# Across-partition turn: full-width 32x32 vector transposes and a round trip through DRAM in place of sixteen block transposes

A Trainium2 kernel in Tile, reviewed for correctness before it was run.

## The reference

~~~python
import math
import jax, jax.numpy as jnp
from jax import lax
import numpy as np
D_MODEL = 2048
BATCH = 1
SEQ = 256
DEPTH = 1
M_HEADS = 8
M_QK_DIM = 128
M_V_DIM = 256
M_CHUNK = 64
CONV_K = 4
M_QK = M_HEADS * M_QK_DIM
M_V = M_HEADS * M_V_DIM
D_HEADS = 8
D_QK_DIM = 128
D_V_DIM = 2 * D_QK_DIM
D_Q = D_HEADS * 2 * D_QK_DIM
D_V = D_HEADS * D_V_DIM
Q_BLOCK = 128
D_FF = -(-8 * D_MODEL // 768) * 256
EPS = 1e-6
IN_SIZES = (M_QK, M_QK, M_V, M_V, M_HEADS, M_HEADS, D_Q, D_Q, D_V, D_MODEL, D_MODEL)
N_IN = sum(IN_SIZES)
kernel_name = "hybrid_mlstm_diffattn_gated_block"
def rmsnorm(x, w):
    xf = x.astype(jnp.float32)
    y = xf * lax.rsqrt(jnp.mean(xf * xf, axis=-1, keepdims=True) + EPS)
    return (y * w.astype(jnp.float32)).astype(x.dtype)
def head_rmsnorm(x, w):
    B, S, H, d = x.shape
    xf = x.astype(jnp.float32)
    y = xf * lax.rsqrt(jnp.mean(xf * xf, axis=-1, keepdims=True) + EPS)
    return y.reshape(B, S, H * d) * w.astype(jnp.float32)
def split_in(proj):
    outs, off = [], 0
    for n in IN_SIZES:
        outs.append(proj[..., off:off + n])
        off += n
    return outs
def causal_dwconv(u, w, b):
    C = u.shape[-1]
    y = lax.conv_general_dilated(u, w[:, None, :].astype(u.dtype), window_strides=(1,),
                                 padding=[(CONV_K - 1, 0)],
                                 dimension_numbers=('NWC', 'WIO', 'NWC'),
                                 feature_group_count=C)
    return y + b.astype(u.dtype)
def mlstm_chunkwise(q, k, v, ig, lf):
    B, S, H, dk = q.shape
    dv = v.shape[-1]
    nc = S // M_CHUNK
    def chunks(t):
        t = t.reshape((B, nc, M_CHUNK) + t.shape[2:])
        return t.transpose((1, 0, 3, 2) + tuple(range(4, t.ndim)))
    tril = jnp.tril(jnp.ones((M_CHUNK, M_CHUNK), dtype=bool))
    def step(carry, xs):
        C, n, m = carry
        qc, kc, vc, igc, lfc = xs
        b = jnp.cumsum(lfc, axis=-1)
        log_d = jnp.where(tril, b[..., :, None] - b[..., None, :] + igc[..., None, :], -jnp.inf)
        log_inter = b + m[..., None]
        m_row = jnp.maximum(log_inter, jnp.max(log_d, axis=-1))
        dmat = jnp.exp(log_d - m_row[..., None])
        inter = jnp.exp(log_inter - m_row)
        s = jnp.einsum('bhld,bhsd->bhls', qc, kc) * dmat
        num = jnp.einsum('bhls,bhsv->bhlv', s, vc) + inter[..., None] * jnp.einsum('bhvd,bhld->bhlv', C, qc)
        den = jnp.sum(s, axis=-1) + inter * jnp.einsum('bhd,bhld->bhl', n, qc)
        h = num / jnp.maximum(jnp.abs(den), jnp.exp(-m_row))[..., None]
        bL = b[..., -1]
        log_w = bL[..., None] - b + igc
        m_new = jnp.maximum(bL + m, jnp.max(log_w, axis=-1))
        w = jnp.exp(log_w - m_new[..., None])
        decay = jnp.exp(bL + m - m_new)
        C_new = decay[..., None, None] * C + jnp.einsum('bhl,bhlv,bhld->bhvd', w, vc, kc)
        n_new = decay[..., None] * n + jnp.einsum('bhl,bhld->bhd', w, kc)
        return (C_new, n_new, m_new), h
    init = (jnp.zeros((B, H, dv, dk), jnp.float32), jnp.zeros((B, H, dk), jnp.float32),
            jnp.zeros((B, H), jnp.float32))
    _, hs = lax.scan(step, init, (chunks(q), chunks(k), chunks(v), chunks(ig), chunks(lf)))
    return hs.transpose(1, 0, 3, 2, 4).reshape(B, S, H, dv)
def diff_attention(q, k, v, lam):
    B, S, H, _, d = q.shape
    dv = v.shape[-1]
    nb = S // Q_BLOCK
    kt = k.transpose(0, 2, 3, 1, 4)
    vt = v.transpose(0, 2, 1, 3)
    qb = (q * (d ** -0.5)).reshape(B, nb, Q_BLOCK, H, 2, d).transpose(1, 0, 3, 4, 2, 5)
    kpos = jnp.arange(S)
    def block(args):
        qblk, start = args
        s = jnp.einsum('bhcqd,bhckd->bhcqk', qblk, kt).astype(jnp.float32)
        qpos = start + jnp.arange(Q_BLOCK)
        mask = kpos[None, :] <= qpos[:, None]
        p = jax.nn.softmax(jnp.where(mask, s, -jnp.inf), axis=-1)
        a = p[:, :, 0] - lam * p[:, :, 1]
        return jnp.einsum('bhqk,bhkv->bhqv', a.astype(v.dtype), vt)
    out = lax.map(block, (qb, jnp.arange(nb, dtype=jnp.int32) * Q_BLOCK))
    return out.transpose(1, 0, 3, 2, 4).reshape(B, S, H, dv)
def hybrid_mixer(h, w_in, conv_w, conv_b, b_ig, b_fg, m_norm_w, lq1, lk1, lq2, lk2,
                 d_norm_w, w_bm, w_bd, w_out, lam_init):
    B, S, _ = h.shape
    proj = h @ w_in
    mq, mk, mv, mo, mi, mf, dq, dk, dv, gm, gd = split_in(proj)
    qk = jax.nn.silu(causal_dwconv(jnp.concatenate([mq, mk], axis=-1), conv_w, conv_b))
    q = qk[..., :M_QK].reshape(B, S, M_HEADS, M_QK_DIM).astype(jnp.float32)
    k = qk[..., M_QK:].reshape(B, S, M_HEADS, M_QK_DIM).astype(jnp.float32) * (M_QK_DIM ** -0.5)
    v = mv.reshape(B, S, M_HEADS, M_V_DIM).astype(jnp.float32)
    ig = (mi + b_ig).astype(jnp.float32)
    lf = jax.nn.log_sigmoid((mf + b_fg).astype(jnp.float32))
    hm = mlstm_chunkwise(q, k, v, ig, lf)
    hm = jax.nn.sigmoid(mo) * head_rmsnorm(hm, m_norm_w).astype(h.dtype)
    lam = (jnp.exp(jnp.sum(lq1.astype(jnp.float32) * lk1.astype(jnp.float32)))
           - jnp.exp(jnp.sum(lq2.astype(jnp.float32) * lk2.astype(jnp.float32))) + lam_init)
    hd = diff_attention(dq.reshape(B, S, D_HEADS, 2, D_QK_DIM), dk.reshape(B, S, D_HEADS, 2, D_QK_DIM),
                        dv.reshape(B, S, D_HEADS, D_V_DIM), lam)
    hd = (head_rmsnorm(hd, d_norm_w) * (1.0 - lam_init)).astype(h.dtype)
    y = jax.nn.sigmoid(gm) * (hm @ w_bm) + jax.nn.sigmoid(gd) * (hd @ w_bd)
    return y @ w_out
def swiglu(h, w_gate, w_up, w_down):
    return (jax.nn.silu(h @ w_gate) * (h @ w_up)) @ w_down
def setup_inputs(seed: int = 0) -> dict:
    key = jax.random.key(seed)
    ks = jax.random.split(key, 24)
    nrm = lambda k, shape, s: jax.random.normal(k, shape, jnp.float32) * s
    L = DEPTH
    f_bias = jnp.linspace(3.0, 6.0, M_HEADS, dtype=jnp.float32)[None, :] + nrm(ks[6], (L, M_HEADS), 0.1)
    return {
        "x": nrm(ks[0], (BATCH, SEQ, D_MODEL), 1.0),
        "attn_norm_w": 1.0 + nrm(ks[1], (L, D_MODEL), 0.02),
        "w_in": nrm(ks[2], (L, D_MODEL, N_IN), D_MODEL ** -0.5),
        "conv_w": nrm(ks[3], (L, CONV_K, 2 * M_QK), CONV_K ** -0.5),
        "conv_b": nrm(ks[4], (L, 2 * M_QK), 0.01),
        "b_igate": nrm(ks[5], (L, M_HEADS), 0.1),
        "b_fgate": f_bias,
        "mlstm_norm_w": 1.0 + nrm(ks[7], (L, M_V), 0.02),
        "lambda_q1": nrm(ks[8], (L, D_QK_DIM), 0.1),
        "lambda_k1": nrm(ks[9], (L, D_QK_DIM), 0.1),
        "lambda_q2": nrm(ks[10], (L, D_QK_DIM), 0.1),
        "lambda_k2": nrm(ks[11], (L, D_QK_DIM), 0.1),
        "diff_norm_w": 1.0 + nrm(ks[12], (L, D_V), 0.02),
        "w_branch_m": nrm(ks[13], (L, M_V, D_MODEL), M_V ** -0.5),
        "w_branch_d": nrm(ks[14], (L, D_V, D_MODEL), D_V ** -0.5),
        "w_out": nrm(ks[15], (L, D_MODEL, D_MODEL), D_MODEL ** -0.5),
        "ffn_norm_w": 1.0 + nrm(ks[16], (L, D_MODEL), 0.02),
        "w_ffn_gate": nrm(ks[17], (L, D_MODEL, D_FF), D_MODEL ** -0.5),
        "w_ffn_up": nrm(ks[18], (L, D_MODEL, D_FF), D_MODEL ** -0.5),
        "w_ffn_down": nrm(ks[19], (L, D_FF, D_MODEL), D_FF ** -0.5),
        "final_norm_w": 1.0 + nrm(ks[20], (D_MODEL,), 0.02),
    }
def reference(x, attn_norm_w, w_in, conv_w, conv_b, b_igate, b_fgate, mlstm_norm_w,
              lambda_q1, lambda_k1, lambda_q2, lambda_k2, diff_norm_w, w_branch_m, w_branch_d,
              w_out, ffn_norm_w, w_ffn_gate, w_ffn_up, w_ffn_down, final_norm_w):
    for l in range(DEPTH):
        lam_init = 0.8 - 0.6 * math.exp(-0.3 * l)
        h = rmsnorm(x, attn_norm_w[l])
        x = x + hybrid_mixer(h, w_in[l], conv_w[l], conv_b[l], b_igate[l], b_fgate[l], mlstm_norm_w[l],
                             lambda_q1[l], lambda_k1[l], lambda_q2[l], lambda_k2[l], diff_norm_w[l],
                             w_branch_m[l], w_branch_d[l], w_out[l], lam_init)
        h = rmsnorm(x, ffn_norm_w[l])
        x = x + swiglu(h, w_ffn_gate[l], w_ffn_up[l], w_ffn_down[l])
    return rmsnorm(x, final_norm_w)
_drawn_inputs = setup_inputs
def setup_inputs(seed=0):
    import zlib
    import numpy as np
    out = dict(_drawn_inputs(seed))
    spreads = {}
    factors = {'attn_norm_w': 2.947,
     'conv_b': 62.071,
     'b_igate': 200.0,
     'mlstm_norm_w': 81.374,
     'lambda_k1': 2.859,
     'diff_norm_w': 64.996,
     'ffn_norm_w': 12.69,
     'final_norm_w': 23.781}
    for name, (base, spread) in spreads.items():
        noise = np.random.default_rng([zlib.crc32(name.encode()), seed]).standard_normal(out[name].shape)
        drawn = base * np.exp(spread * noise) if base else spread * noise
        out[name] = __import__('jax').numpy.asarray(drawn.astype(out[name].dtype))
    for name, factor in factors.items():
        out[name] = (out[name] * factor).astype(out[name].dtype)
    return out
~~~

## The kernel before

This version passed the check below.

Parts that the change does not touch are left out, as marked.

~~~python
import math
import concourse.bass as bass
import concourse.tile as tile
from concourse import mybir
from concourse._compat import with_exitstack
from concourse.masks import make_identity
F32 = mybir.dt.float32
F32R = mybir.dt.float32r
I32 = mybir.dt.int32
AF = mybir.ActivationFunctionType
ALU = mybir.AluOpType
AX = mybir.AxisListType
P = 128
S = 256
TT = S // P
D = 2048
NK = D // P
NH = 8
DK = 128
DV = 256
DFF = 5632
CONV_K = 4
EPS = 1e-6
LAM_INIT = 0.8 - 0.6 * math.exp(-0.3 * 0)
NEG = -1.0e30
OFF_MQ, OFF_MK, OFF_MV, OFF_MO = 0, 1024, 2048, 4096
OFF_MI = 6144
OFF_DQ, OFF_DK, OFF_DV = 6160, 8208, 10256
OFF_GM, OFF_GD = 12304, 14352
N_C4 = 25
N_T2 = 9
AHEAD = 4
ORDER = (
    "mq0 mk0 mo0 mo1 mv0 mv1 mq1 mk1 mo2 mo3 mv2 mv3 gm0 gm1 gm2 gm3 bm0 bm1 bm2 bm3 "
    "dq0 dk0 dv0 dq1 dk1 dv1 dq2 dk2 dv2 dq3 dk3 dv3 gd0 gd1 gd2 gd3 bd0 bd1 bd2 bd3"
)
N_WARM = (6, 2)
TURN = {"q0", "k0", "hm1", "hm2", "hm3", "dq", "dk", "hd3", "y", "x1", "x1last", "g", "glast4"}
@with_exitstack
def hybrid_block(ctx, tc, x, attn_norm_w, w_in, conv_w, conv_b, b_igate, b_fgate, mlstm_norm_w,
                 lambda_q1, lambda_k1, lambda_q2, lambda_k2, diff_norm_w, w_branch_m, w_branch_d,
                 w_out, ffn_norm_w, w_ffn_gate, w_ffn_up, w_ffn_down, final_norm_w, out):
    nc = tc.nc
    PS = bass.MemoryType.PSUM
    traced0 = len(nc.cur_bb.bb.instructions)
    cp = ctx.enter_context(tc.tile_pool(name="cp", bufs=1))
    wp = ctx.enter_context(tc.tile_pool(name="wp", bufs=5))
    c4p = ctx.enter_context(tc.tile_pool(name="c4p", bufs=N_C4))
    vap = ctx.enter_context(tc.tile_pool(name="vap", bufs=4))
    smp = ctx.enter_context(tc.tile_pool(name="smp", bufs=4))
    accp = ctx.enter_context(tc.tile_pool(name="accp", bufs=4, space=PS))
    trp = ctx.enter_context(tc.tile_pool(name="trp", bufs=2, space=PS))
    atp = ctx.enter_context(tc.tile_pool(name="atp", bufs=2, space=PS))
    def c4(shape, name, dt=F32):
        return c4p.tile(shape, dt, tag="c4", name=name)
    def small(shape, name, dt=F32, bufs=4):
        return smp.tile(shape, dt, tag=name, name=name, bufs=bufs)
    def t2(shape, name, dt=F32):
        return smp.tile(shape, dt, tag="t2", name=name, bufs=N_T2)
    def at():
        return atp.tile([P, 512], F32, tag="at", name="ps_at")
    class Side:
        def __init__(self):
            self.active, self.lanes = [], {}
        def spawn(self, gen):
            t = [0, gen, False]
            self.active.append(t)
            return t
        def push(self, lane, gen):
            self.lanes.setdefault(lane, []).append(gen)
        def tick(self):
            for q in self.lanes.values():
                if q and (not isinstance(q[0], list)):
                    q[0] = self.spawn(q[0])
            for t in list(self.active):
                if t[0] > 0:
                    t[0] -= 1
                    continue
                try:
                    t[0] = next(t[1]) or 0
                except StopIteration:
                    t[2] = True
                    self.active.remove(t)
                    for q in self.lanes.values():
                        if q and q[0] is t:
                            q.pop(0)
        def until(self, cond, what=""):
            while not cond():
                self.tick()
    side = Side()
    class Split:
        def __init__(self, n4, name):
            self.hi, self.lo, self.ready, self.name = [None] * n4, [None] * n4, [False] * n4, name
        def alloc(self, g):
            self.hi[g] = c4([P, 4, S], f"{self.name}h{g}", F32R)
            self.lo[g] = c4([P, 4, S], f"{self.name}l{g}", F32R)
            return self.hi[g], self.lo[g]
        def get(self, kt, tt):
            sl = slice(tt * P, (tt + 1) * P)
            return self.hi[kt // 4][:, kt % 4, sl], self.lo[kt // 4][:, kt % 4, sl]
    def three(o, a, b, first, last):
        nc.tensor.matmul(o, lhsT=a[0], rhs=b[0], start=first, stop=False)
        nc.tensor.matmul(o, lhsT=a[0], rhs=b[1], start=False, stop=False)
        nc.tensor.matmul(o, lhsT=a[1], rhs=b[0], start=False, stop=last)
    def transpose_half(src, dst, g, pr, scale_col=None):
        hi, lo = dst.hi[g], dst.lo[g]
        ps = trp.tile([P, 2, S], F32, tag="tr", name="ps_tr")
        for j in range(2):
            for tt in range(TT):
                nc.tensor.transpose(ps[:, j, tt * P:(tt + 1) * P], src(tt, 2 * pr + j), ident)
        if scale_col is None:
            h = hi[:, 2 * pr:2 * pr + 2]
            nc.scalar.copy(out=h, in_=ps)
            nc.vector.tensor_tensor(out=lo[:, 2 * pr:2 * pr + 2], in0=ps, in1=h.bitcast(F32),
                                    op=ALU.subtract)
        else:
            for j in range(2):
                k = 2 * pr + j
                nc.scalar.activation(out=hi[:, k], in_=ps[:, j], func=AF.Identity, scale=scale_col(4 * g + k))
            for j in range(2):
                k = 2 * pr + j
                nc.vector.scalar_tensor_tensor(out=lo[:, k], in0=ps[:, j], scalar=scale_col(4 * g + k),
                                               in1=hi[:, k].bitcast(F32), op0=ALU.mult, op1=ALU.subtract)
    def across_task(kind, tile, dst, g, scale_col=None, rate=2):
        if kind in TURN:
            yield from turn_task(tile, dst, g, scale_col, rate)
        else:
            yield from transpose_task(lambda tt, j: tile[:, tt, j * P:(j + 1) * P], dst, g, scale_col)
    def transpose_task(src, dst, g, scale_col=None):
        yield 2
        dst.alloc(g)
        transpose_half(src, dst, g, 0, scale_col)
        yield 2
        transpose_half(src, dst, g, 1, scale_col)
        dst.ready[g] = True
    def turn(src, t, rate=2):
        for n in range(16):
            a, b = n // 4, n % 4
            i = src[32 * a:32 * a + 32].rearrange("p t (k q f) -> p t k q f", q=4, f=32)[:, :, :, b]
            o = t[32 * b:32 * b + 32].rearrange("p k (t q s) -> p t k q s", q=4, s=32)[:, :, :, a]
            nc.vector.transpose(out=o, in_=i)
            if n % rate == rate - 1:
                yield
    def turn_task(src, dst, g, scale_col=None, rate=2):
        yield 1
        t = c4([P, 4, S], "turned")
        yield from turn(src, t, rate)
        hi, lo = dst.alloc(g)
        for k in range(0, 4, 2):
            if scale_col is None:
                nc.scalar.copy(out=hi[:, k:k + 2], in_=t[:, k:k + 2])
                nc.vector.tensor_tensor(out=lo[:, k:k + 2], in0=t[:, k:k + 2], in1=hi[:, k:k + 2].bitcast(F32),
                                        op=ALU.subtract)
            else:
                for j in (k, k + 1):
                    sc = scale_col(4 * g + j)
                    nc.scalar.activation(out=hi[:, j], in_=t[:, j], func=AF.Identity, scale=sc)
                    nc.vector.scalar_tensor_tensor(out=lo[:, j], in0=t[:, j], scalar=sc, in1=hi[:, j].bitcast(F32),
                                                   op0=ALU.mult, op1=ALU.subtract)
            if k == 0:
                yield
        yield
        dst.ready[g] = True
    class Product:
        def __init__(self, xt, w, c0, kts, name, done, first_kt=0):
            self.xt, self.done, self.name, self.k0, self.c0, self.kts = xt, done, name, first_kt, c0, kts
            self.w = w.rearrange("(kt p) n -> p kt n", p=P)
            self.groups = [kts[i:i + 4] for i in range(0, len(kts), 4)]
            self.hooks, self.ahead, self.by_token, self.steps = {}, AHEAD, False, {}
    class Feed:
        def __init__(self):
            self.groups, self.units, self.nload, self.nsplit = [], [], 0, 0
            self.raw, self.parts, self.part = {}, {}, 0
        def add(self, p):
            p.unit0 = len(self.units)
            for g in p.groups:
                self.groups.append((p, g))
                for j in range(0, len(g), 2):
                    self.units.append((p, len(self.groups) - 1, j))
            p.units = list(range(p.unit0, len(self.units)))
        def load(self, hook=None):
            if self.nload == len(self.groups):
                return
            p, g = self.groups[self.nload]
            raw = wp.tile([P, 4, 512], F32, tag="wr", name=f"wr_{p.name}", bufs=3)
            step = p.steps.get(g[0], 4)
            for j in range(0, 4, step):
                if hook is not None:
                    hook(j)
                nc.sync.dma_start(out=raw[:, j:j + step],
                                  in_=p.w[:, g[0] + j:g[0] + j + step, p.c0:p.c0 + 512])
            self.raw[self.nload] = raw
            self.nload += 1
        def split(self, step=2):
            p, gi, j = self.units[self.nsplit]
            i = self.part
            if i == 0:
                if p.by_token:
                    hi, lo = c4([P, 2, 512], "wht", F32R), c4([P, 2, 512], "wlt", F32R)
                else:
                    hi = wp.tile([P, 2, 512], F32R, tag="wh", name=f"wh_{p.name}")
                    lo = wp.tile([P, 2, 512], F32R, tag="wl", name=f"wl_{p.name}")
                self.parts[self.nsplit] = (hi, lo)
            hi, lo = self.parts[self.nsplit]
            r = self.raw[gi][:, j + i:j + i + step]
            nc.scalar.copy(out=hi[:, i:i + step], in_=r)
            nc.vector.tensor_tensor(out=lo[:, i:i + step], in0=r, in1=hi[:, i:i + step].bitcast(F32),
                                    op=ALU.subtract)
            self.part += step
            if self.part == 2:
# ... lines 211 to 219 left out
    def run(p):
        acc = [accp.tile([P, 512], F32, tag="acc", name=f"acc_{p.name}_{tt}") for tt in range(TT)]
        if p.by_token:
            p.start()
        for tts in ([(0,), (1,)] if p.by_token else [(0, 1)]):
            for u in p.units:
                _, gi, j = feed.units[u]
# ... lines 227 to 229 left out
                for i, kt in enumerate(kts):
                    if kt in p.hooks:
                        p.hooks[kt]()
                    hi, lo = feed.parts[u]
                    g = (kt - p.k0) // 4
                    side.until(lambda: p.xt.ready[g], p.name)
                    b = (hi[:, i], lo[:, i])
                    if p is first and kt == 0:
                        for n, (xi, wi) in enumerate(((0, 0), (1, 0), (0, 1))):
                            for tt in tts:
                                nc.tensor.matmul(acc[tt], lhsT=p.xt.get(0, tt)[xi], rhs=b[wi], start=n == 0, stop=False)
                    else:
                        for tt in tts:
                            three(acc[tt], p.xt.get(kt - p.k0, tt), b, kt == p.kts[0], kt == p.kts[-1])
# ... lines 244 to 248 left out
    def rsqrt(v, n, name):
        iv = small([P, n], f"rsi{n}", I32)
        nc.vector.tensor_scalar(out=iv, in0=v.bitcast(I32), scalar1=1, scalar2=None,
                                op0=ALU.logical_shift_right)
        hv = small([P, n], f"rsh{n}")
        nc.vector.tensor_scalar(out=hv, in0=v, scalar1=-0.5, scalar2=None, op0=ALU.mult)
        y = small([P, n], f"rsy{n}")
        nc.vector.tensor_scalar(out=y.bitcast(I32), in0=iv, scalar1=-1.0, scalar2=1597463007.0,
                                op0=ALU.mult, op1=ALU.add)
        for i in range(3):
            t = small([P, n], f"rst{n}")
            if n == 1:
                nc.vector.scalar_tensor_tensor(out=t, in0=y, scalar=hv, in1=y, op0=ALU.mult, op1=ALU.mult)
            else:
                nc.vector.tensor_tensor(out=t, in0=y, in1=y, op=ALU.mult)
                nc.vector.tensor_tensor(out=t, in0=t, in1=hv, op=ALU.mult)
            y2 = small([P, n], f"rs_{name}" if i == 2 else f"rsy{n}")
            nc.vector.scalar_tensor_tensor(out=y2, in0=t, scalar=1.5, in1=y, op0=ALU.add, op1=ALU.mult)
            y = y2
        return y
    def mean_sq(ss, n, parts, name):
# ... lines 270 to 274 left out
        return v2
    def square_sum(src, acc):
        junk = t2([P, 512], "junk")
        nc.scalar.activation(out=junk[:, 0:src.shape[-1]], in_=src, func=AF.Square, accum_out=acc)
    allk = list(range(NK))
    XT = Split(4, "xt")
# ... lines 281 to 284 left out
    def load_x(c, i, n):
        m = 512 // n
        t = c4([P, TT, m], f"x{c}")
        nc.sync.dma_start(out=t, in_=x_v[c][:, :, i * m:(i + 1) * m])
        xs.setdefault(c, []).append(t)
    def x_cols(c, k):
        n = len(xs[c])
        f = k * P % (512 // n)
        return xs[c][k * n // 4][:, :, f:f + P]
    nwa = c4([80, P], "nwa")
    nwb = c4([64, P], "nwb")
    rows = lambda v: v.rearrange("(r c) -> r c", c=P)
    nc.scalar.dma_start(out=nwa[0:16, :], in_=rows(attn_norm_w[0]))
    wz = c4([P, P], "wz")
    nc.vector.memset(wz, 0.0)
    ident = cp.tile([P, P], F32, name="ident")
    make_identity(nc, ident)
    warm = small([P, 1], "warm", bufs=1)
    nc.scalar.activation(out=warm, in_=ident[:, 0:1], func=AF.Square)
    mask_st = cp.tile([P, S], F32, name="mask_st")
    mask_ts = cp.tile([P, P], F32, name="mask_ts")
    nc.gpsimd.memset(mask_st, 0.0)
    nc.gpsimd.affine_select(out=mask_st[:, 0:P], in_=mask_st[:, 0:P], compare_op=ALU.is_ge, fill=NEG,
                            base=0, pattern=[[1, P]], channel_multiplier=-1)
    nc.gpsimd.memset(mask_ts, 0.0)
    nc.gpsimd.affine_select(out=mask_ts, in_=mask_ts, compare_op=ALU.is_ge, fill=NEG,
                            base=0, pattern=[[-1, P]], channel_multiplier=1)
    nw = cp.tile([P, 80], F32, name="nw")
    cw = cp.tile([P, 64], F32, name="cw")
# ... lines 314 to 318 left out
    cw_col = lambda j, ft: cw[:, j * 16 + ft:j * 16 + ft + 1]
    ssx = small([P, TT, 8], "ssx", bufs=1)
    nc.vector.memset(ssx, 0.0)
    def warm_up(n):
        wps = accp.tile([P, 512], F32, tag="acc", name="ps_warm")
        for _ in range(n):
            nc.tensor.matmul(wps[:, 0:P], lhsT=wz, rhs=wz, start=True, stop=True)
    def xt_half(c, pr, step):
        if pr == 0:
            XT.alloc(c)
        for k in (2 * pr, 2 * pr + 1):
            ps = trp.tile([P, 512], F32, tag="tr", name="ps_x") if k % 2 == 0 else at()
            for tt in range(TT):
                nc.tensor.transpose(ps[:, tt * P:(tt + 1) * P], x_cols(c, k)[:, tt], ident)
            hi, sc = XT.hi[c][:, k], attn_col(4 * c + k)
            nc.scalar.activation(out=hi, in_=ps[:, 0:S], func=AF.Identity, scale=sc)
            nc.vector.scalar_tensor_tensor(out=XT.lo[c][:, k], in0=ps[:, 0:S], scalar=sc, in1=hi.bitcast(F32),
                                           op0=ALU.mult, op1=ALU.subtract)
            if k % 2 == 1 or step == 1:
                feed.split(step)
# ... lines 339 to 361 left out
    def param_task():
# ... lines 363 to 367 left out
        ps = trp.tile([P, 512], F32, tag="tr", name="ps_nw")
# ... lines 369 to 373 left out
    def tokens_of(acc, name):
        tok = c4([P, TT, 512], f"tok_{name}")
        for tt in range(TT):
            nc.scalar.activation(out=tok[:, tt], in_=acc[tt], func=AF.Identity, scale=r1(tt))
        return tok
    def values_of(acc, hi, lo):
        for tt in range(TT):
            a = acc[tt].rearrange("p (h d) -> p h d", d=DV)
            nc.scalar.activation(out=hi[:, tt, :, 0:DV], in_=a, func=AF.Identity, scale=r1(tt))
            nc.vector.scalar_tensor_tensor(out=lo[:, tt, :, 0:DV], in0=a, scalar=r1(tt),
                                           in1=hi[:, tt, :, 0:DV].bitcast(F32), op0=ALU.mult, op1=ALU.subtract)
    def sigmoid_of(acc, dst):
        for tt in range(TT):
            nc.scalar.activation(out=dst[:, tt], in_=acc[tt], func=AF.Sigmoid, scale=r1(tt))
    gt = {}
    wg_raw = []
    def gates_load():
        raw = c4([P, NK, 16], "wg_raw")
        nc.sync.dma_start(out=raw, in_=w_in[0].rearrange("(kt p) n -> p kt n", p=P)[:, :, OFF_MI:OFF_MI + 16])
        bg = small([NH, 2], "bg", bufs=1)
        nc.sync.dma_start(out=bg[:, 0:1], in_=b_igate.rearrange("o h -> h o"))
        nc.sync.dma_start(out=bg[:, 1:2], in_=b_fgate.rearrange("o h -> h o"))
        wg_raw.extend((raw, bg))
    def gates_task():
        raw, bg = wg_raw
        sel = c4([NH, NH, P], "sel")
        nc.gpsimd.memset(sel, 1.0)
        nc.gpsimd.affine_select(out=sel, in_=sel, compare_op=ALU.is_equal, fill=0.0, base=0,
                                pattern=[[-1, NH], [0, P]], channel_multiplier=1)
        nc.scalar.activation(out=warm, in_=ident[:, 0:1], func=AF.Ln, bias=1.0)
        yield 1
        selr = c4([NH, NH, P], "selr", F32R)
        nc.vector.tensor_copy(out=selr, in_=sel)
        wgs = [c4([P, NK // 2, P], f"wg{i}", F32R) for i in range(2)]
        for i in range(2):
            r = raw[:, i * 8:(i + 1) * 8].rearrange("p k (q c) -> p k q c", c=NH)
            v = wgs[i].rearrange("p k (q c) -> p k q c", c=32)
            nc.vector.tensor_copy(out=wgs[i], in_=wz[:, None, :].to_broadcast([P, NK // 2, P]))
            nc.vector.tensor_copy(out=v[:, :, 0:2, 0:NH], in_=r)
            nc.vector.tensor_tensor(out=v[:, :, 2:4, 0:NH], in0=r, in1=v[:, :, 0:2, 0:NH].bitcast(F32),
                                    op=ALU.subtract)
            yield 1
        ps = at()
# ... lines 417 to 422 left out
        for kt in allk:
            wk = wgs[kt // 8][:, kt % 8]
            nc.tensor.matmul(ps[:, 0:S], lhsT=wk, rhs=XT.hi[kt // 4][:, kt % 4], start=(kt == 0), stop=False)
            nc.tensor.matmul(ps[:, 0:S], lhsT=wk, rhs=XT.lo[kt // 4][:, kt % 4], start=False, stop=(kt == NK - 1))
            if kt % 4 == 3:
                yield 0
        ga = c4([NH, 4, S], "ga")
        gb = c4([NH, 4, S], "gb")
        ig, z, nz, e = (ga[:, i] for i in range(4))
        b, A, M, ones = (gb[:, i] for i in range(4))
        nc.gpsimd.memset(ones, 1.0)
        for i, t in enumerate((ig, z)):
            hi_, lo_ = slice(32 * i, 32 * i + NH), slice(64 + 32 * i, 64 + 32 * i + NH)
            nc.vector.tensor_tensor(out=t, in0=ps[lo_, 0:S], in1=r1row[lo_], op=ALU.mult)
            nc.vector.tensor_tensor(out=nz, in0=ps[hi_, 0:S], in1=r1row[hi_], op=ALU.mult)
            nc.vector.scalar_tensor_tensor(out=t, in0=nz, scalar=bg[:, i:i + 1], in1=t, op0=ALU.add, op1=ALU.add)
        nc.vector.tensor_scalar(out=nz, in0=z, scalar1=-1.0, scalar2=None, op0=ALU.mult)
        nc.vector.tensor_tensor(out=nz, in0=z, in1=nz, op=ALU.min)
        yield 1
        nc.scalar.activation(out=e, in_=nz, func=AF.Exp)
        nc.scalar.activation(out=e, in_=e, func=AF.Ln, bias=1.0)
        yield 1
        nc.vector.scalar_tensor_tensor(out=z, in0=z, scalar=0.0, in1=e, op0=ALU.min, op1=ALU.subtract)
        nc.vector.tensor_tensor_scan(out=b, data0=ones, data1=z, initial=0.0, op0=ALU.mult, op1=ALU.add)
        nc.vector.tensor_tensor(out=A, in0=ig, in1=b, op=ALU.subtract)
        yield
        nc.vector.tensor_tensor_scan(out=M, data0=ones, data1=A, initial=0.0, op0=ALU.mult, op1=ALU.max)
        nc.vector.tensor_tensor(out=b, in0=b, in1=M, op=ALU.add)
        nMh = cp.tile([NH, S], F32R, name="nMh")
        nMl = cp.tile([NH, S], F32R, name="nMl")
        nc.vector.tensor_scalar(out=nMh, in0=M, scalar1=-1.0, scalar2=None, op0=ALU.mult)
        nc.vector.scalar_tensor_tensor(out=nMl, in0=M, scalar=-1.0, in1=nMh.bitcast(F32), op0=ALU.mult, op1=ALU.subtract)
        yield 3
        ps2 = at()
        for i, src in ((0, A), (1, b)):
            for tt in range(TT):
                o = (i * TT + tt) * NH
                nc.tensor.transpose(ps2[:, o:o + NH], src[:, tt * P:(tt + 1) * P], ident[0:NH, 0:NH])
        At = cp.tile([P, TT, NH], F32, name="At")
        Et = cp.tile([P, TT, NH], F32, name="Et")
        nc.vector.tensor_copy(out=At, in_=ps2[:, 0:TT * NH].rearrange("p (t h) -> p t h", h=NH))
        nc.scalar.activation(out=Et, in_=ps2[:, TT * NH:2 * TT * NH].rearrange("p (t h) -> p t h", h=NH),
                             func=AF.Exp, scale=-1.0)
        gt.update(nMh=nMh, nMl=nMl, At=At, Et=Et, sel=selr)
    def conv_task(tok, ft0, dst):
# ... lines 468 to 471 left out
        if dst.name in TURN:
            t = c4([P, 4, S], "turned")
            yield from turn(tok, t)
        for pr in range(2):
            y = t2([P, 2, S], "cv")
            if dst.name in TURN:
                ps = t[:, 2 * pr:2 * pr + 2]
            else:
                ps = trp.tile([P, 2, S], F32, tag="tr", name="ps_cv")
# ... lines 481 to 484 left out
            for d in range(CONV_K):
                for j in range(2):
                    ft = ft0 + 2 * pr + j
                    if d == 0:
                        nc.vector.tensor_scalar(out=y[:, j], in0=ps[:, j], scalar1=cw_col(3, ft),
                                                scalar2=cb_col(ft), op0=ALU.mult, op1=ALU.add)
                    else:
                        nc.vector.scalar_tensor_tensor(out=y[:, j, d:], in0=ps[:, j, :S - d],
                                                       scalar=cw_col(3 - d, ft), in1=y[:, j, d:],
# ... lines 494 to 496 left out
            z = t2([P, 2, S], "cz")
            nc.scalar.activation(out=z, in_=y, func=AF.Silu)
            h = dst.hi[0][:, 2 * pr:2 * pr + 2]
            nc.scalar.copy(out=h, in_=z)
            yield 1
            nc.vector.tensor_tensor(out=dst.lo[0][:, 2 * pr:2 * pr + 2], in0=z, in1=h.bitcast(F32), op=ALU.subtract)
        yield 2
        dst.ready[0] = True
    def parts_of(t, h, sl):
        return t.hi[0][:, h, sl], t.lo[0][:, h, sl]
    LOW, HIGH, ALL = slice(0, P), slice(P, S), slice(0, S)
    def mlstm_head(h, h4, q, k, va, j, hraw, ssq):
# ... lines 509 to 515 left out
        yield 1
        nc.scalar.activation(out=nm[:, 0:S], in_=nm[:, 0:S], func=AF.Exp, bias=At[:, 0, h:h + 1])
        nc.scalar.activation(out=nm[:, S:384], in_=nm[:, S:384], func=AF.Exp, bias=At[:, 1, h:h + 1])
        yield 1
        sc = at()
        three(sc[:, 0:S], parts_of(k, h4, LOW), parts_of(q, h4, ALL), True, True)
        three(sc[:, S:384], parts_of(k, h4, HIGH), parts_of(q, h4, HIGH), True, True)
        pt = t2([P, 384], "pt")
        nc.vector.scalar_tensor_tensor(out=pt, in0=sc[:, 0:384], scalar=DK ** -0.5, in1=nm,
                                       op0=ALU.mult, op1=ALU.mult)
        yield 1
        ph = t2([P, 384], "ph", F32R)
        pl = t2([P, 384], "pl", F32R)
        nc.scalar.copy(out=ph, in_=pt)
        nc.vector.tensor_tensor(out=pl, in0=pt, in1=ph.bitcast(F32), op=ALU.subtract)
        yield 6
        os = [at() for tt in range(TT)]
        for tt in range(TT):
            blocks = [(0, 0)] if tt == 0 else [(P, 0), (S, 1)]
            for i, (c, sb) in enumerate(blocks):
                three(os[tt][:, 0:DV + 2], (ph[:, c:c + P], pl[:, c:c + P]), (va[0][:, sb, j], va[1][:, sb, j]),
                      i == 0, i == len(blocks) - 1)
        dn = small([P, TT, 2], "dn")
        for tt, o in enumerate(os):
            nc.vector.tensor_scalar(out=dn[:, tt, 0:1], in0=o[:, DV:DV + 1], scalar1=-1.0, scalar2=None, op0=ALU.mult)
        for tt, o in enumerate(os):
            nc.vector.tensor_scalar(out=dn[:, tt, 1:2], in0=o[:, DV:DV + 1], scalar1=dn[:, tt, 0:1],
                                    scalar2=Et[:, tt, h:h + 1], op0=ALU.max, op1=ALU.max)
        nc.vector.reciprocal(out=dn[:, :, 1:2], in_=dn[:, :, 1:2])
        for tt, o in enumerate(os):
            nc.vector.tensor_scalar(out=hraw[:, tt, j], in0=o[:, 0:DV], scalar1=dn[:, tt, 1:2], scalar2=None,
                                    op0=ALU.mult)
        yield 2
# ... lines 549 to 557 left out
    def mlstm_group(g, q, k, va):
        while not (gt and q.ready[0] and k.ready[0]):
            yield
        hraw = c4([P, TT, 2, DV], "hraw")
        ssq = small([P, 4], "ssq")
        ts = []
# ... lines 564 to 579 left out
        yield 2
        side.push("across", across_task(f"hm{g}", hraw.rearrange("p t h d -> p t (h d)"), hmT, g, mn_col, 1 if g < 2 else 2))
    qk = {}
    def conv_done(side_name, half):
        def f(acc):
            tok = tokens_of(acc, "cv")
            dst = Split(1, f"{side_name}{half}")
            qk[side_name] = dst
            side.push("conv", conv_task(tok, (0 if side_name == "q" else 8) + 4 * half, dst))
        return f
    def mv_done(g):
        def f(acc):
            hi = vap.tile([P, TT, 2, DV + 2], F32R, tag="va", name="vah")
            lo = vap.tile([P, TT, 2, DV + 2], F32R, tag="va", name="val")
            values_of(acc, hi, lo)
            for tt in range(TT):
                nc.gpsimd.tensor_copy(out=hi[:, tt, :, DV:DV + 2], in_=one0[:, 0])
                nc.gpsimd.tensor_copy(out=lo[:, tt, :, DV:DV + 2], in_=one0[:, 1])
            side.push("groups", mlstm_group(g, qk["q"], qk["k"], (hi, lo)))
        return f
    def mo_done(g):
        def f(acc):
            t = c4([P, TT, 512], "so")
            sigmoid_of(acc, t)
            so[g] = t
        return f
    ys, sgd = [], []
    def gate_done(dst, name):
        def f(acc):
            t = c4([P, TT, 512], name)
            sigmoid_of(acc, t)
            dst.append(t)
# ... lines 612 to 617 left out
    nlam = cp.tile([P, 1], F32, name="nlam")
    def lambda_task():
        lamt = c4([P, 4, DK], "lamt")
        for i, l in enumerate((lambda_q1, lambda_k1, lambda_q2, lambda_k2)):
            nc.sync.dma_start(out=lamt[:, i], in_=l[0].partition_broadcast(P))
        yield 8
        lsum = small([P, 2], "lsum", bufs=1)
        for i in range(2):
            nc.vector.tensor_tensor(out=lamt[:, 2 * i], in0=lamt[:, 2 * i], in1=lamt[:, 2 * i + 1], op=ALU.mult)
            nc.vector.tensor_reduce(out=lsum[:, i:i + 1], in_=lamt[:, 2 * i], axis=AX.X, op=ALU.add)
        yield 1
        lexp = small([P, 2], "lexp", bufs=1)
        nc.scalar.activation(out=lexp, in_=lsum, func=AF.Exp)
        yield 1
        nc.vector.scalar_tensor_tensor(out=nlam, in0=lexp[:, 1:2], scalar=-LAM_INIT, in1=lexp[:, 0:1],
                                       op0=ALU.add, op1=ALU.subtract)
    SCL = DK ** -0.5
    hdT = Split(4, "hdT")
    def diff_head(j, q, k, dv, hd, ssq):
        prs, zss = [], []
        for tt in range(TT):
            n = P * (tt + 1)
            sc = atp.tile([P, 2, S], F32, tag="at", name="ps_at")
            pr = t2([P, 2, S], "pr")
            mx = small([P, 2], "mx")
            for c in range(2):
                three(sc[:, c, 0:n], parts_of(q, 2 * j + c, slice(tt * P, (tt + 1) * P)),
                      parts_of(k, 2 * j + c, slice(0, n)), True, True)
            if tt:
                nc.scalar.copy(out=pr[:, :, 0:P], in_=sc[:, :, 0:P])
            for c in range(2):
                nc.vector.tensor_tensor(out=pr[:, c, n - P:n], in0=sc[:, c, n - P:n], in1=mask_ts, op=ALU.add)
            nc.vector.tensor_reduce(out=mx, in_=pr[:, :, 0:n], axis=AX.X, op=ALU.max)
            nc.vector.tensor_scalar(out=mx, in0=mx, scalar1=-SCL, scalar2=None, op0=ALU.mult)
            yield 1
            zs = small([P, 2], "zs")
            for c in range(2):
                nc.scalar.activation(out=pr[:, c, 0:n], in_=pr[:, c, 0:n], func=AF.Exp, scale=SCL,
                                     bias=mx[:, c:c + 1], accum_out=zs[:, c:c + 1])
            prs.append(pr)
            zss.append(zs)
        yield 1
        for tt in range(TT):
# ... lines 661 to 664 left out
            nc.vector.tensor_tensor(out=rz[:, 1:2], in0=rz[:, 1:2], in1=nlam, op=ALU.mult)
            nc.vector.tensor_scalar(out=pr[:, 1, 0:n], in0=pr[:, 1, 0:n], scalar1=rz[:, 1:2], scalar2=None,
                                    op0=ALU.mult)
            nc.vector.scalar_tensor_tensor(out=pr[:, 0, 0:n], in0=pr[:, 0, 0:n], scalar=rz[:, 0:1],
# ... lines 669 to 671 left out
        psa = trp.tile([P, 512], F32, tag="tr", name="ps_aT")
# ... lines 673 to 677 left out
        al = t2([P, 384], "al", F32R)
        nc.scalar.copy(out=ah, in_=psa[:, 0:384])
        nc.vector.tensor_tensor(out=al, in0=psa[:, 0:384], in1=ah.bitcast(F32), op=ALU.subtract)
        del prs
        yield 4
        for tt in range(TT):
            o = at()
            for sb in range(tt + 1):
                c = (tt + sb) * P
                three(o[:, 0:DV], (ah[:, c:c + P], al[:, c:c + P]), (dv[0][:, sb, j], dv[1][:, sb, j]),
                      sb == 0, sb == tt)
            nc.scalar.copy(out=hd[:, tt, j], in_=o[:, 0:DV])
            yield 1
            square_sum(hd[:, tt, j], ssq[:, 2 * tt + j:2 * tt + j + 1])
    def diff_group(g, q, k, dv):
        while not (q.ready[0] and k.ready[0]):
            yield
        hd = c4([P, TT, 2, DV], "hd")
        ssq = small([P, 4], "ssq")
        ts = []
# ... lines 698 to 705 left out
        for tt in range(TT):
            for j in range(2):
                nc.vector.tensor_scalar(out=hd[:, tt, j], in0=hd[:, tt, j],
                                        scalar1=rs[:, 2 * tt + j:2 * tt + j + 1], scalar2=None, op0=ALU.mult)
        yield 2
        side.push("across", across_task(f"hd{g}", hd.rearrange("p t h d -> p t (h d)"), hdT, g, dn_col))
    def feat_done(side_name):
        def f(acc):
            tok = tokens_of(acc, "dqk")
            dst = Split(1, f"d{side_name}")
            qk[side_name] = dst
            side.push("conv", across_task("d" + side_name, tok, dst, 0, rate=2))
        return f
    def dv_done(g):
        def f(acc):
            hi, lo = c4([P, TT, 2, DV], "dvh", F32R), c4([P, TT, 2, DV], "dvl", F32R)
            values_of(acc, hi, lo)
            side.push("groups", diff_group(g, qk["q"], qk["k"], (hi, lo)))
        return f
    yT = Split(4, "yT")
    x1T = Split(4, "x1T")
    x1 = []
    rs2 = []
    ss1 = small([P, TT, 4], "ss1", bufs=1)
    r2 = lambda tt: rs2[0][:, tt:tt + 1]
    def bd_done(c):
        def f(acc):
            s = sgd[c]
            for tt in range(TT):
                nc.vector.tensor_tensor(out=s[:, tt], in0=acc[tt], in1=s[:, tt], op=ALU.mult)
                nc.vector.tensor_tensor(out=s[:, tt], in0=ys[c][:, tt], in1=s[:, tt], op=ALU.add)
            ys[c] = None
            t = c4([P, TT, 512], f"x1_{c}")
            nc.sync.dma_start(out=t, in_=x_v[c])
            x1.append(t)
            side.push("tr", across_task("y" if c < 3 else "ylast", s, yT, c, None, 2 if c < 3 else 4))
        return f
    def wo_done(c):
        def f(acc):
            t = x1[c]
            for tt in range(TT):
                nc.vector.tensor_tensor(out=t[:, tt], in0=acc[tt], in1=t[:, tt], op=ALU.add)
            side.push("tr", across_task("x1" if c < 3 else "x1last", t, x1T, c, ffn_col, 2 if c < 3 else 4))
            side.push("sq", wo_squares(c))
        return f
# ... lines 751 to 760 left out
    def fg_done(f_):
        def f(acc):
            g = c4([P, TT, 512], "g")
            for tt in range(TT):
                nc.scalar.activation(out=g[:, tt], in_=acc[tt], func=AF.Silu, scale=r2(tt))
            gs[f_] = g
        return f
    def fu_done(f_, gT, i):
        def f(acc):
            g = gs.pop(f_)
            for tt in range(TT):
                nc.vector.scalar_tensor_tensor(out=g[:, tt], in0=acc[tt], scalar=r2(tt), in1=g[:, tt],
                                               op0=ALU.mult, op1=ALU.mult)
            side.push("tr", across_task("g" if i < len(gT.hi) - 1 else f"glast{len(gT.hi)}", g, gT, i, None, 2 if i < len(gT.hi) - 1 else 4))
        return f
    ss2 = small([P, TT, 4], "ss2", bufs=1)
    fw = []
    def load_fw():
        for i in range(2):
            t = c4([P, 2, 512], f"fw{i}")
            nc.sync.dma_start(out=t.rearrange("p a b -> p (a b)"),
                              in_=final_norm_w[1024 * i:1024 * (i + 1)].partition_broadcast(P))
# ... lines 783 to 874 left out
    ps = trp.tile([P, 512], F32, tag="tr", name="ps_nwa")
    nc.tensor.transpose(ps[:, 0:16], nwa[0:16, :], ident[0:16, 0:16])
    nc.vector.tensor_copy(out=nw[:, 0:16], in_=ps[:, 0:16])
    one0 = cp.tile([P, 2, 2, 2], F32, name="one0")
# ... lines 879 to 892 left out
    for i in nc.cur_bb.bb.instructions[traced0:]:
        before = last_on.get(i.engine)
        if before is not None:
            tc.add_manual_dep(i, before.name,
# ... lines 897 to 899 left out
_INS = ['x', 'attn_norm_w', 'w_in', 'conv_w', 'conv_b', 'b_igate', 'b_fgate', 'mlstm_norm_w',
        'lambda_q1', 'lambda_k1', 'lambda_q2', 'lambda_k2', 'diff_norm_w', 'w_branch_m', 'w_branch_d',
        'w_out', 'ffn_norm_w', 'w_ffn_gate', 'w_ffn_up', 'w_ffn_down', 'final_norm_w']
_OUTS = [((1, 256, 2048), 'float32')]
def kernel(**inputs):
# ... lines 905 to 911 left out
    for name in _INS:
        a = _np.ascontiguousarray(inputs[name])
        arrays[f"in_{name}_dram"] = a
        args.append(nc.dram_tensor(f"in_{name}_dram", a.shape, _mybir.dt.from_np(a.dtype), kind="ExternalInput").ap())
    for i, (shape, dtype) in enumerate(_OUTS):
        dt = _mybir.dt.from_np(_np.dtype(dtype))
        args.append(nc.dram_tensor(f"out_{i}_dram", shape, dt, kind="ExternalOutput").ap())
# ... lines 919 to 924 left out
~~~

## The change

The change makes turning a token-major tile into a feature-major one cheaper for VectorE. Two 128-partition vector transposes turn every 32x32 block inside its own quadrant. One DMA then writes the result to a DRAM scratch tile, and four DMAs bring it back with the quadrants exchanged. The task waits `TURN_WAIT` ticks to cover the DMA latency, then makes the high and low float32r parts through rearranged views, with a scaled intermediate where a norm weight applies.

~~~diff
--- before.py
+++ after.py
@@ -29,8 +29,9 @@
 OFF_GM, OFF_GD = 12304, 14352
 N_C4 = 25
 N_T2 = 9
 AHEAD = 4
+TURN_WAIT = 6
 ORDER = (
     "mq0 mk0 mo0 mo1 mv0 mv1 mq1 mk1 mo2 mo3 mv2 mv3 gm0 gm1 gm2 gm3 bm0 bm1 bm2 bm3 "
     "dq0 dk0 dv0 dq1 dk1 dv1 dq2 dk2 dv2 dq3 dk3 dv3 gd0 gd1 gd2 gd3 bd0 bd1 bd2 bd3"
 )
@@ -47,8 +48,9 @@
     wp = ctx.enter_context(tc.tile_pool(name="wp", bufs=5))
     c4p = ctx.enter_context(tc.tile_pool(name="c4p", bufs=N_C4))
     vap = ctx.enter_context(tc.tile_pool(name="vap", bufs=4))
     smp = ctx.enter_context(tc.tile_pool(name="smp", bufs=4))
+    drp = ctx.enter_context(tc.tile_pool(name="drp", bufs=3, space=bass.MemoryType.DRAM))
     accp = ctx.enter_context(tc.tile_pool(name="accp", bufs=4, space=PS))
     trp = ctx.enter_context(tc.tile_pool(name="trp", bufs=2, space=PS))
     atp = ctx.enter_context(tc.tile_pool(name="atp", bufs=2, space=PS))
     def c4(shape, name, dt=F32):
@@ -142,22 +144,36 @@
             if n % rate == rate - 1:
                 yield
     def turn_task(src, dst, g, scale_col=None, rate=2):
         yield 1
-        t = c4([P, 4, S], "turned")
-        yield from turn(src, t, rate)
+        y = c4([P, 4, 4, TT, 32], "turned")
+        for tt in range(TT):
+            nc.vector.transpose(out=y[:, :, :, tt].rearrange("p b k s -> p k b s"),
+                                in_=src[:, tt].rearrange("p (k b f) -> p k b f", k=4, f=32))
+            yield
+        d = drp.tile([4, 32, 4, 256], F32, tag="d", name="across")
+        nc.gpsimd.dma_start(out=d.rearrange("a f b n -> (a f) (b n)"), in_=y.rearrange("p b k t s -> p (b k t s)"))
+        t = c4([P, 4, 4 * TT, 32], "across")
+        for b in range(4):
+            nc.gpsimd.dma_start(out=t[32 * b:32 * b + 32].rearrange("p a u s -> p a (u s)"),
+                                in_=d[:, :, b].rearrange("a f n -> f a n"))
+        yield TURN_WAIT
         hi, lo = dst.alloc(g)
+        z = None if scale_col is None else c4([P, 4, S], "scaled")
         for k in range(0, 4, 2):
+            def i(k, n):
+                return t[:, :, TT * k:TT * (k + n)].rearrange("p a u s -> p u a s")
+            def o(x, k, n):
+                return x[:, k:k + n].rearrange("p k (t a s) -> p (k t) a s", t=TT, s=32)
             if scale_col is None:
-                nc.scalar.copy(out=hi[:, k:k + 2], in_=t[:, k:k + 2])
-                nc.vector.tensor_tensor(out=lo[:, k:k + 2], in0=t[:, k:k + 2], in1=hi[:, k:k + 2].bitcast(F32),
-                                        op=ALU.subtract)
+                nc.scalar.copy(out=o(hi, k, 2), in_=i(k, 2))
+                nc.vector.tensor_tensor(out=o(lo, k, 2), in0=i(k, 2), in1=o(hi, k, 2).bitcast(F32), op=ALU.subtract)
             else:
                 for j in (k, k + 1):
-                    sc = scale_col(4 * g + j)
-                    nc.scalar.activation(out=hi[:, j], in_=t[:, j], func=AF.Identity, scale=sc)
-                    nc.vector.scalar_tensor_tensor(out=lo[:, j], in0=t[:, j], scalar=sc, in1=hi[:, j].bitcast(F32),
-                                                   op0=ALU.mult, op1=ALU.subtract)
+                    nc.scalar.activation(out=o(z, j, 1), in_=i(j, 1), func=AF.Identity, scale=scale_col(4 * g + j))
+                nc.scalar.copy(out=hi[:, k:k + 2], in_=z[:, k:k + 2])
+                nc.vector.tensor_tensor(out=lo[:, k:k + 2], in0=z[:, k:k + 2], in1=hi[:, k:k + 2].bitcast(F32),
+                                        op=ALU.subtract)
             if k == 0:
                 yield
         yield
         dst.ready[g] = True
~~~

## The check

The check is the build for the chip, then a run in the instruction-level simulator with its race detector on. The run must end, and the outputs must be finite and agree with the reference within bounds. The ways it can end:

A. it passes
B. a data race: two accesses to the same memory (SBUF, PSUM or DRAM) that nothing orders, a PSUM bank conflict among them
C. a semaphore race: a wait that different increments can meet, or an increment or clear that is not ordered with a wait and can change what the wait sees
D. deadlock or hang: instructions wait on each other for ever, whether the build finds the cycle, the simulator stops, or the run times out
E. NaN or inf turns up in an output or on the way
F. wrong values: finite, but they differ from the reference by more than the check allows
G. a read of memory that was never written or still holds another tile's data, or an access out of bounds
H. the build refuses the kernel: no space, an operand or instruction that the hardware rules do not allow, or a check of the builder such as low-precision accumulation
I. the chip stops the program with an error

## The review, before the run

**Layout.** The Trainium skill, "VectorE: DVE Perf Modes", says the vector transpose turns 32x32 blocks independently. This gives `y[32a+f, b, k, tt, s] = src[token tt*128+32a+s, feature 128k+32b+f]`.
- The store uses `"a f b n -> (a f) (b n)"`, so `d[a, f, b, (k t s)]` holds the same element, with n = 4*2*32 = 256.
- The load for each b puts `d[:, :, b]` as `f a n` into partitions 32b..32b+31. So `t[32b+f, a, 2k+tt, s]` is feature 128k+32b+f of token 128tt+32a+s.
- `i(k, n)` takes u from 2k to 2(k+n) and reorders to `u a s`.
- `o` splits S as `(t a s)` and merges `(k t)`, whose strides 256 and 128 do merge.
- Both sides are [128, 2n, 4, 32] and name the same element. `scale_col(4 * g + j)` is still per feature partition.

**Access patterns.** No later dimension steps partitions, and quadrants are reached through dim 0 in four separate loads. The transpose output has three free dimensions, as the old one did. The new `tensor_tensor` has three, as in `gates_task` (`out=v[:, :, 2:4, 0:NH]`). `bitcast` on a rearranged view is used there too. The ACTIVATE inputs now also have three free dimensions, which the visible old code does not exercise; this is a small builder risk.

**Uninitialised reads.** The two transposes cover all of `y`. The four loads cover all 128 partitions and 1024 words of `t`. `z[:, k:k+2]` is written for j = k and k+1 before it is copied. Nothing is read early.

**Ordering.** VectorE writes `y`, the store reads it, four loads read `d`, and ScalarE and VectorE read `t`. The Trainium skill, "DMA: Bandwidth & Descriptors", says a shared queue does not order a DMA that reads what another wrote. Here `d` is a pool tile, so the framework tracks the dependency and places the completion wait. `TURN_WAIT` is only scheduling and correctness does not rest on it.

**GpSimd queue.** The loads block Pool until the store lands, and the `tensor_copy` calls in `mv_done` wait behind them. All these dependencies point backward in trace order, so the per-engine manual order adds no cycle.

**The c4 slots deserve the least trust.** `N_C4 = 25` is unchanged, and adding SBUF slots looks hard with pools near 200 KiB. In trace order the source dies at the second transpose, `y` dies at the store, and `t` takes the place of the old `turned`. Unscaled tasks therefore need no more slots than before. Scaled tasks need one more, `z`, beside `t`, `hi` and `lo`.
- `hm3`: XT 8, hmT 8, gates 4, `t`, `z` = 22.
- `hd3`: XT 8, hdT 8, ys 4, `t`, `z` = 22, plus up to three `sgd` tiles while gd3 runs = 25. The fourth `sgd` tile is written only after XT's last matmul.
- `hm2`: XT 8, hmT 6, so3 1, q and k 4, `selr` 1, one gate, perhaps hraw of group 3, `t`, `z` = about 24. A second gate or `lamt` at that moment would bring it to 25.
- `x1` for c = 2: yT 8, x1 4, x1T 6, `t`, `z` = 20, perhaps `fw` 2.

Tick counts move little. At rate 2, `hi` and `lo` come one tick later, at rate 1 seven earlier, and at rate 4 five later. These counts fit, but the main schedule is left out, so a slot cycle cannot be fully excluded.

**PSUM.** The changed code touches no bank.

**Numerics.** The product is rounded to fp32 in `z` and then split as `hi` plus `z - hi`. That costs one fp32 rounding, far below any reasonable bound. The unscaled path computes the same values as before.

**Space.** The new pool is in DRAM. The tiles `y`, `t` and `z` are 4 KiB per partition, the existing c4 size.

Chances: A 0.65, B 0.05, C 0.03, D 0.14, E 0.01, F 0.04, G 0.02, H 0.05, I 0.01.

Forecast: A

## The result

The version passed the check. It also gave the right result on a Trainium2 chip.

## An earlier try

An earlier version of this change was refused by the build:

~~~text
ValueError: only gpsimd can initiate dmas that cast (dtypes that differ, or float32r to float32r), but attempted to cast in_=AP(tensor=DRamTensorHandle(name='in_w_in_dram', shape=VecI64([1, 2048, 16400]), dtype=dt.float32r, base_partition=0, manual_sbuf_range=None, manual_base_name=None, donated_from=None), offset=0, ap=[[16400, 128], [2099200, 1], [1, 512]], const_val=None, runtime_checks=(), dep_tracking_offset=None) to out=AP(tensor=Tile(name='wr_mq0_117', shape=VecI64([128, 4, 512]), dtype=dt.float32r, base_partition=0, manual_sbuf_range=None, manual_base_name=None, donated_from=None), offset=0, ap=[[2048, 128], [512, 1], [1, 512]], const_val=None, runtime_checks=(), dep_tracking_offset=None)
  line 920, in kernel: hybrid_block(tc, *args)
  line 871, in hybrid_block: feed.load(lambda j: load_x(c, 1, 2) if j == 2 else None)
  line 190, in load: nc.sync.dma_start(out=raw[:, j:j + step],
~~~

From that version to this one:

~~~diff
--- before.py
+++ after.py
@@ -24,36 +24,38 @@
 LAM_INIT = 0.8 - 0.6 * math.exp(-0.3 * 0)
 NEG = -1.0e30
 OFF_MQ, OFF_MK, OFF_MV, OFF_MO = 0, 1024, 2048, 4096
 OFF_MI = 6144
 OFF_DQ, OFF_DK, OFF_DV = 6160, 8208, 10256
 OFF_GM, OFF_GD = 12304, 14352
 N_C4 = 25
 N_T2 = 9
 AHEAD = 4
+TURN_WAIT = 6
 ORDER = (
     "mq0 mk0 mo0 mo1 mv0 mv1 mq1 mk1 mo2 mo3 mv2 mv3 gm0 gm1 gm2 gm3 bm0 bm1 bm2 bm3 "
     "dq0 dk0 dv0 dq1 dk1 dv1 dq2 dk2 dv2 dq3 dk3 dv3 gd0 gd1 gd2 gd3 bd0 bd1 bd2 bd3"
 )
 N_WARM = (6, 2)
 TURN = {"q0", "k0", "hm1", "hm2", "hm3", "dq", "dk", "hd3", "y", "x1", "x1last", "g", "glast4"}
 @with_exitstack
 def hybrid_block(ctx, tc, x, attn_norm_w, w_in, conv_w, conv_b, b_igate, b_fgate, mlstm_norm_w,
                  lambda_q1, lambda_k1, lambda_q2, lambda_k2, diff_norm_w, w_branch_m, w_branch_d,
                  w_out, ffn_norm_w, w_ffn_gate, w_ffn_up, w_ffn_down, final_norm_w, out):
     nc = tc.nc
     PS = bass.MemoryType.PSUM
     traced0 = len(nc.cur_bb.bb.instructions)
     cp = ctx.enter_context(tc.tile_pool(name="cp", bufs=1))
     wp = ctx.enter_context(tc.tile_pool(name="wp", bufs=5))
     c4p = ctx.enter_context(tc.tile_pool(name="c4p", bufs=N_C4))
     vap = ctx.enter_context(tc.tile_pool(name="vap", bufs=4))
     smp = ctx.enter_context(tc.tile_pool(name="smp", bufs=4))
+    drp = ctx.enter_context(tc.tile_pool(name="drp", bufs=3, space=bass.MemoryType.DRAM))
     accp = ctx.enter_context(tc.tile_pool(name="accp", bufs=4, space=PS))
     trp = ctx.enter_context(tc.tile_pool(name="trp", bufs=2, space=PS))
     atp = ctx.enter_context(tc.tile_pool(name="atp", bufs=2, space=PS))
     def c4(shape, name, dt=F32):
         return c4p.tile(shape, dt, tag="c4", name=name)
     def small(shape, name, dt=F32, bufs=4):
         return smp.tile(shape, dt, tag=name, name=name, bufs=bufs)
     def t2(shape, name, dt=F32):
         return smp.tile(shape, dt, tag="t2", name=name, bufs=N_T2)
@@ -137,32 +139,46 @@
         for n in range(16):
             a, b = n // 4, n % 4
             i = src[32 * a:32 * a + 32].rearrange("p t (k q f) -> p t k q f", q=4, f=32)[:, :, :, b]
             o = t[32 * b:32 * b + 32].rearrange("p k (t q s) -> p t k q s", q=4, s=32)[:, :, :, a]
             nc.vector.transpose(out=o, in_=i)
             if n % rate == rate - 1:
                 yield
     def turn_task(src, dst, g, scale_col=None, rate=2):
         yield 1
-        t = c4([P, 4, S], "turned")
-        yield from turn(src, t, rate)
+        y = c4([P, 4, 4, TT, 32], "turned")
+        for tt in range(TT):
+            nc.vector.transpose(out=y[:, :, :, tt].rearrange("p b k s -> p k b s"),
+                                in_=src[:, tt].rearrange("p (k b f) -> p k b f", k=4, f=32))
+            yield
+        d = drp.tile([4, 32, 4, 256], F32, tag="d", name="across")
+        nc.gpsimd.dma_start(out=d.rearrange("a f b n -> (a f) (b n)"), in_=y.rearrange("p b k t s -> p (b k t s)"))
+        t = c4([P, 4, 4 * TT, 32], "across")
+        for b in range(4):
+            nc.gpsimd.dma_start(out=t[32 * b:32 * b + 32].rearrange("p a u s -> p a (u s)"),
+                                in_=d[:, :, b].rearrange("a f n -> f a n"))
+        yield TURN_WAIT
         hi, lo = dst.alloc(g)
+        z = None if scale_col is None else c4([P, 4, S], "scaled")
         for k in range(0, 4, 2):
+            def i(k, n):
+                return t[:, :, TT * k:TT * (k + n)].rearrange("p a u s -> p u a s")
+            def o(x, k, n):
+                return x[:, k:k + n].rearrange("p k (t a s) -> p (k t) a s", t=TT, s=32)
             if scale_col is None:
-                nc.scalar.copy(out=hi[:, k:k + 2], in_=t[:, k:k + 2])
-                nc.vector.tensor_tensor(out=lo[:, k:k + 2], in0=t[:, k:k + 2], in1=hi[:, k:k + 2].bitcast(F32),
-                                        op=ALU.subtract)
+                nc.scalar.copy(out=o(hi, k, 2), in_=i(k, 2))
+                nc.vector.tensor_tensor(out=o(lo, k, 2), in0=i(k, 2), in1=o(hi, k, 2).bitcast(F32), op=ALU.subtract)
             else:
                 for j in (k, k + 1):
-                    sc = scale_col(4 * g + j)
-                    nc.scalar.activation(out=hi[:, j], in_=t[:, j], func=AF.Identity, scale=sc)
-                    nc.vector.scalar_tensor_tensor(out=lo[:, j], in0=t[:, j], scalar=sc, in1=hi[:, j].bitcast(F32),
-                                                   op0=ALU.mult, op1=ALU.subtract)
+                    nc.scalar.activation(out=o(z, j, 1), in_=i(j, 1), func=AF.Identity, scale=scale_col(4 * g + j))
+                nc.scalar.copy(out=hi[:, k:k + 2], in_=z[:, k:k + 2])
+                nc.vector.tensor_tensor(out=lo[:, k:k + 2], in0=z[:, k:k + 2], in1=hi[:, k:k + 2].bitcast(F32),
+                                        op=ALU.subtract)
             if k == 0:
                 yield
         yield
         dst.ready[g] = True
     class Product:
         def __init__(self, xt, w, c0, kts, name, done, first_kt=0):
             self.xt, self.done, self.name, self.k0, self.c0, self.kts = xt, done, name, first_kt, c0, kts
             self.w = w.rearrange("(kt p) n -> p kt n", p=P)
             self.groups = [kts[i:i + 4] for i in range(0, len(kts), 4)]
@@ -176,39 +192,39 @@
             for g in p.groups:
                 self.groups.append((p, g))
                 for j in range(0, len(g), 2):
                     self.units.append((p, len(self.groups) - 1, j))
             p.units = list(range(p.unit0, len(self.units)))
         def load(self, hook=None):
             if self.nload == len(self.groups):
                 return
             p, g = self.groups[self.nload]
-            raw = wp.tile([P, 4, 512], F32R, tag="wr", name=f"wr_{p.name}", bufs=3)
+            raw = wp.tile([P, 4, 512], F32, tag="wr", name=f"wr_{p.name}", bufs=3)
             step = p.steps.get(g[0], 4)
             for j in range(0, 4, step):
                 if hook is not None:
                     hook(j)
                 nc.sync.dma_start(out=raw[:, j:j + step],
-                                  in_=p.w.bitcast(F32R)[:, g[0] + j:g[0] + j + step, p.c0:p.c0 + 512])
+                                  in_=p.w[:, g[0] + j:g[0] + j + step, p.c0:p.c0 + 512])
             self.raw[self.nload] = raw
             self.nload += 1
         def split(self, step=2):
             p, gi, j = self.units[self.nsplit]
             i = self.part
             if i == 0:
                 if p.by_token:
                     hi, lo = c4([P, 2, 512], "wht", F32R), c4([P, 2, 512], "wlt", F32R)
                 else:
                     hi = wp.tile([P, 2, 512], F32R, tag="wh", name=f"wh_{p.name}")
                     lo = wp.tile([P, 2, 512], F32R, tag="wl", name=f"wl_{p.name}")
                 self.parts[self.nsplit] = (hi, lo)
             hi, lo = self.parts[self.nsplit]
-            r = self.raw[gi][:, j + i:j + i + step].bitcast(F32)
+            r = self.raw[gi][:, j + i:j + i + step]
             nc.scalar.copy(out=hi[:, i:i + step], in_=r)
             nc.vector.tensor_tensor(out=lo[:, i:i + step], in0=r, in1=hi[:, i:i + step].bitcast(F32),
                                     op=ALU.subtract)
             self.part += step
             if self.part == 2:
                 self.part = 0
                 self.nsplit += 1
                 if j == 2:
                     del self.raw[gi]
~~~

## Which parts matter

Each of these was run through the same check:

- the change without its part at lines 146 to 159 (from `t = c4([P, 4, S], "turned")`) of the kernel before: passed the check

## Why

**Values.** The whole move is a renaming of indices, and three places carry it.

- Each vector transpose turns 32x32 blocks in place in their quadrant, so block (k, b) must land in block (k, b). The output view `y[:, :, :, tt].rearrange("p b k s -> p k b s")` does that. Both k and b are 4, so leaving out the rearrange would still match in shape and would exchange feature blocks: wrong values (not run).
- `d[:, :, b].rearrange("a f n -> f a n")` takes feature lane f as the partition and source quadrant a as a free index. So `t[32b+f, a, 2k+tt, s]` is feature 128k+32b+f of token 128tt+32a+s.
- `o` merges `(k t)`, matching `u` in `t[:, :, TT * k:TT * (k + n)]`. With n = 2, k and t are both 2, so `(t k)` would also keep the sizes and would mix tokens with features, but its strides 128 and 256 do not merge into one dimension (not run).

The check compares with the reference and passed, which confirms the composition.

**Partitions.** No on-chip access pattern reaches a quadrant through a later dimension. `t[32 * b:32 * b + 32]` selects the destination partitions in dim 0, with one DMA per b. On the source side, `a` is a DRAM index.

**Order across the round trip.** The store and the four loads share the gpsimd queue, which does not by itself order a write and a later read of the same bytes. `d` comes from `drp.tile(...)`, so the framework tracks its accesses and places the wait. The engines' reads of `t` are tracked in the same way. The run had the race detector on and passed. `yield TURN_WAIT` only shifts where later instructions stand in the code; it is not a synchronisation. A raw DRAM buffer outside the tracking, with the delay relied on instead, would have lost the order (not run).

**Coverage.** The two transposes fill all 4 x 4 x 2 x 32 = 1024 words per partition of `y`. The four loads fill 128 partitions of `t` with 4 x 8 x 32 = 1024 words each. Both columns of `z[:, k:k + 2]` are written by the `for j in (k, k + 1)` loop before the copy reads them.

**Slots.** `N_C4` stays 25 while a scaled task now allocates `y`, `t` and `z` beside `hi` and `lo`, where it had one `turned` tile. `y` has no reader after the store, and `t` and `z` each take 4 KiB per partition, the existing slot size. The build found no slot cycle. The spare margin is not settled, since much of the schedule is left out.

**Numerics.** The scaled path rounds the product to fp32 in `z` and splits that. The old path subtracted `hi` from the product inside one instruction. The bounds accept the result.

**What the other runs decide.** The earlier try still had the old `turn_task`. It was refused at `feed.load`, because weights were loaded from a `bitcast(F32R)` view into a float32r tile on `nc.sync`. The builder calls float32r to float32r a cast that "only gpsimd can initiate". The present version loads `raw` as F32 and forms float32r in `split`. That refusal says nothing about the round trip, whose tiles `y`, `d` and `t` are all F32. The change without the new task body passed as well; it leaves only an unused constant and an unused DRAM pool, so it shows those two to be harmless and no more. That the new turn is faster is not shown.

## On a chip

The order of the store to `d` and the loads from `d` rests on the completion wait, since the Trainium skill, "DMA: Bandwidth & Descriptors", says only the completion semaphore orders two such DMAs. The chip run gave the right result, so no loss of that order showed there; how much time VectorE gains, or loses while GpSimd generates descriptors, rests on nothing shown.

## The review in hindsight

The forecast was right. Two steps decided it: the index trace ending in "Both sides are [128, 2n, 4, 32] and name the same element", and the finding that "`TURN_WAIT` is only scheduling and correctness does not rest on it", because `d` is a pool tile.

The slot section is looser than it reads. It states that "the source dies at the second transpose, `y` dies at the store". That is the last access inside the task (an `x1` source is also kept in the list `x1`), but the generator frame still holds both names until the task ends. Lines such as `del prs` and `ys[c] = None` suggest that Python references may bear on when a tile is released. If they do, the counts of 20 to 25 would rise by up to two. The passing build shows that the slots suffice, not that those counts are exact.

The review gave the visible index sizes less warning than they deserve: k and b are both 4, so a swapped view of `y` would have kept every size.

## What to carry to other kernels

When a layout change goes through several rearranged views, follow one element by its indices from end to end, above all where two dimensions have the same size and a swap keeps every shape. When data goes out to DRAM and back, look for what orders the write before the read: a tracked tile or a completion wait, never the shared queue or a delay in the code. Check the dtype on both sides of every DMA as well, since the builder refuses float32r to float32r on any queue but gpsimd's.
